# A change to a kernel

A Trainium2 kernel in Tile. Each change is traced through the code before it is run; then its result is given, and at the end why.

## The inputs

From the reference program:

~~~python
D_MODEL = 1024
BATCH = 1
SEQ = 512
DEPTH = 2
NORM_EPS = 1e-6
D_FF = 256 * ((8 * D_MODEL // 3 + 255) // 256)
CHUNK = 64
MIX_W = D_MODEL
M_DH = 64
M_W = MIX_W // 4
M_HEADS = M_W // M_DH
R_DH = 64
R_W = MIX_W // 4
R_HEADS = R_W // R_DH
ROPE_BASE = 10000.0
G_DH = 128
G_W = MIX_W - M_W - R_W
G_HEADS = G_W // G_DH
CONV_K = 4
IN_SIZES = (M_W, M_W, M_W, M_W, M_HEADS, M_HEADS,
            R_W, R_W, R_W, R_W,
            G_W, G_W, G_W, G_W, G_HEADS, G_HEADS)
IN_W = sum(IN_SIZES)
DEPTH_2 = 1
SSM_EXPAND = 2
SSM_D_INNER = SSM_EXPAND * D_MODEL
SSM_HEAD_DIM = 64
SSM_HEADS = SSM_D_INNER // SSM_HEAD_DIM
SSM_GROUPS = 4
SSM_HEADS_PER_GROUP = SSM_HEADS // SSM_GROUPS
SSM_D_STATE = 128
SSM_CONV = 4
SSM_CHUNK = 128
SSM_BC_DIM = SSM_GROUPS * SSM_D_STATE
SSM_CONV_DIM = SSM_D_INNER + 2 * SSM_BC_DIM
SSM_NORM_GROUP = SSM_D_INNER // SSM_GROUPS
SSM_DT_MIN = 0.001
SSM_DT_MAX = 0.1
LRU_WIDTH = 1280
LRU_BLOCKS = 10
LRU_BLOCK = LRU_WIDTH // LRU_BLOCKS
def setup_inputs(seed=0):
    out = dict(first_inputs(seed))
    for name, value in second_inputs(seed + 1).items():
        if name != "x":
            out[name + "_2"] = value
    return out
def setup_inputs(seed=0):
    import zlib
    import numpy as np
    out = dict(_drawn_inputs(seed))
    spreads = {}
    factors = {'m_i_bias': 64.0,
     'm_out_norm': 6.273,
     'r_out_norm': 5.619,
     'g_out_norm': 4.0,
     'ffn2_norm': 4.186,
     'ssm_conv_b_2': 3.849,
     'lru_b_r_2': 57.633,
     'lru_b_i_2': 33.076}
    for name, (base, spread) in spreads.items():
        noise = np.random.default_rng([zlib.crc32(name.encode()), seed]).standard_normal(out[name].shape)
        drawn = base * np.exp(spread * noise) if base else spread * noise
        out[name] = __import__('jax').numpy.asarray(drawn.astype(out[name].dtype))
    for name, factor in factors.items():
        out[name] = (out[name] * factor).astype(out[name].dtype)
    return out
~~~

## The kernel

This version passes the check below. Parts that the changes do not touch are left out, as marked.

~~~python
from contextlib import ExitStack
import numpy as np
import concourse.bass as bass
import concourse.tile as tile
from concourse import mybir
from concourse._compat import with_exitstack
F32 = mybir.dt.float32
F32R = mybir.dt.float32r
AF = mybir.ActivationFunctionType
ALU = mybir.AluOpType
AX = mybir.AxisListType
PE = mybir.EngineType.PE
# ... lines 13 to 15 left out
P = 128
S = 512
NT = S // P
DM = 1024
KB = DM // P
DFF = 2816
FB = DFF // P
DEPTH = 2
# ... lines 24 to 29 stand in the diff
RATE = 0.8
PACE = [0.8, 1.1, 1.0, 0.7]
LPACE = 0.8
LRU = [range(0, 4), range(4, 7), range(7, 10)]
LRU_STARTS = [0, 2, 5]
MH, MD = 4, 64
GH = 4
SH, SP_, SG, SN = 32, 64, 4, 128
# ... lines 38 to 46 left out
def column_layout():
# ... lines 48 to 52 left out
    for l in range(DEPTH):
        add(f"ffn1_{l}", KB)
        add(f"mix_{l}", KB)
        add(f"ffn2_{l}", KB)
        add(f"conv_{l}", 12 * 4)
        add(f"onorm_{l}", KB)
        add(f"rbias_{l}", 1)
    add("norm1", KB)
    add("norm2", KB)
    add("normf", KB)
    add("final", KB)
# ... lines 64 to 78 left out
    add("done", 1)
    return cols, n
COLS, NCOL = column_layout()
CONSTS = ["ident", "ones", "zmask", "causal", "blocks", "m16", "m32", "m64", "perm"]
TABLES = ["cos", "sin", "ret0", "ret1", "ret2", "ret3", "scan1", "scan2"]
def constants():
    p = np.arange(P)[:, None]
    n = np.arange(P)[None, :]
    out = {"ident": (p == n), "ones": np.ones((P, P)), "zmask": np.where(p <= n, 0.0, -BIG), "causal": p <= n}
    for s in (16, 32, 64):
        out[f"m{s}"] = ((p // s) % 2 == 1) & (n // s == p // s - 1)
    out["blocks"] = p // BS == n // BS
    half = MD // 2
    perm = np.zeros((P, P))
    for m in range(P):
        if m % MD < half:
            perm[m + half, m] = -1.0
        else:
            perm[m - half, m] = 1.0
    out["perm"] = perm
    consts = np.stack([np.asarray(out[c], np.float32) for c in CONSTS], axis=1)
    f32 = np.float32
    inv = f32(10000.0) ** (-np.arange(0, MD, 2, dtype=f32) / f32(MD))
    ang = (np.arange(S, dtype=f32)[None, :] * inv[np.arange(P) % half][:, None]).astype(np.float64)
    tabs = {"cos": np.cos(ang), "sin": np.sin(ang)}
    pos = np.arange(S)[None, :] - np.arange(P)[:, None]
    for h in range(MH):
        lg = np.float64(np.log1p(-f32(2.0) ** f32(-5 - h)).astype(f32))
        tabs[f"ret{h}"] = np.where(pos >= 0, np.exp(np.maximum(pos, 0) * lg) * MD ** -0.5, 0.0)
    chunk = (np.arange(S) % P != 0).astype(f32)
    sc = np.zeros((P, S))
    sc[ROW_F:ROW_F + 4] = 1.0
    sc[ROW_G:ROW_G + 4] = chunk
    tabs["scan1"] = sc
    sc = np.zeros((P, S))
    sc[SH:2 * SH] = chunk
    tabs["scan2"] = sc
# ... lines 116 to 134 stand in the diff
        self.cols = self.const.tile([P, NCOL], F32, name="cols")
        nc.sync.dma_start(self.cols, a["cols"])
        self.ealog = self.const.tile([P, DEPTH + 1], F32, name="ealog")
        nc.scalar.activation(self.ealog, self.cols[:, COLS["alog"]:COLS["alog"] + DEPTH + 1], AF.Exp)
        self.h = []
        for k in range(KB):
# ... lines 141 to 148 stand in the diff
        return self.cst[:, CONSTS.index(name), :]
    def cb(self, name, n=NT):
        return self.c(name).unsqueeze(1).to_broadcast([P, n, P])
    def col(self, name, i=0, rows=slice(0, P)):
        j = COLS[name] + i
        return self.cols[rows, j:j + 1]
    def slot(self, name, dt=F32, shape=(P, S)):
        return self.slots.tile(list(shape), dt, name=name, tag="s")
    def mini(self, name, n, tag=None, bufs=4):
        return self.tiny.tile([P, n], F32, name=name, tag=tag or f"t{n}", bufs=bufs)
# ... lines 159 to 176 stand in the diff
        assert o + n <= UNIT
# ... lines 178 to 187 stand in the diff
            wh, wl = self.weight(key + (k,))
            st, en = first and j == 0, last and j == len(xs) - 1
            nc.tensor.matmul(ps, lhsT=wh, rhs=xh, start=st, stop=False)
            nc.tensor.matmul(ps, lhsT=wh, rhs=xl, start=False, stop=False)
            nc.tensor.matmul(ps, lhsT=wl, rhs=xh, start=False, stop=en)
    def mm3_abreast(self, outs, xs):
        for j, x in enumerate(xs):
            for ps, key in outs:
                self.mm3(ps, key, [x], first=j == 0, last=j == len(xs) - 1)
    def split(self, src, name):
        hi, lo = self.slot(name + "h", F32R), self.slot(name + "l", F32R)
        self.nc.scalar.activation(hi, src, AF.Copy)
        self.nc.vector.tensor_tensor(lo, src, hi.bitcast(F32), ALU.subtract)
        return hi, lo
    def rsqrt(self, dst, src, scale, tmp, eps=EPS):
        nc = self.nc
        v, t, r = tmp("rv"), tmp("rt"), tmp("rr")
        nc.vector.tensor_scalar(v, src, scale, eps, ALU.mult, ALU.add)
        with self.tc.manual_schedule(engines={ACT}):
            nc.scalar.activation(t, v, AF.Ln)
            nc.scalar.activation(r, t, AF.Exp, scale=-0.5)
        nc.vector.tensor_tensor(t, r, r, ALU.mult)
        nc.vector.scalar_tensor_tensor(t, v, -0.5, t, ALU.mult, ALU.mult)
        nc.vector.scalar_tensor_tensor(dst, t, 1.5, r, ALU.add, ALU.mult)
    def rsqrt_small(self, dst, src, scale, eps, tmp):
        nc = self.nc
        v, t = tmp("rv"), tmp("rt")
        one = dst.shape[-1] == 1
        nc.vector.tensor_scalar(v, src, scale, eps, ALU.mult, ALU.add)
# ... lines 217 to 229 left out
    def silu2(self, x):
        t = self.slot("th")
        self.nc.scalar.activation(t, x, AF.Tanh, scale=0.5)
        self.nc.vector.scalar_tensor_tensor(x, t, 1.0, x, ALU.add, ALU.mult)
# ... lines 234 to 240 stand in the diff
    def squares(self, k, acc):
        nc = self.nc
        sq = self.slot("sq")
        nc.scalar.activation(sq, self.h[k], AF.Square)
        if acc is None:
            return sq
        new = self.slot("sqa")
        nc.gpsimd.tensor_tensor(new, acc, sq, ALU.add)
        return new
    def total(self, *terms):
        ps = self.ps("nps", tag="mx")
        for i, t in enumerate(terms):
            self.nc.tensor.matmul(ps, lhsT=self.c("ones"), rhs=t, start=i == 0, stop=i == len(terms) - 1)
        return ps
    def root_tok(self, row, scale=1.0 / DM, eps=EPS):
# ... lines 256 to 259 left out
        nc.vector.tensor_reduce(t, v3(d), AX.X, ALU.add)
        rt = self.mini("rtc", NT, tag="rtc", bufs=2)
        self.rsqrt_small(rt, t, scale, eps, lambda n: self.mini(n, NT))
        return rt
    def norm(self, gain):
        xs, acc = [], None
        for k in range(KB):
            xs.append(self.scaled(k, gain))
            acc = self.squares(k, acc)
        r, ps = self.slot("R"), self.total(acc)
        self.rsqrt(r, ps, 1.0 / DM, self.slot)
        return xs, r, ps
    def norm_of_norm(self, gain1, gain2):
        nc = self.nc
        xs, acc1, acc2 = [], None, None
        for k in range(KB):
            acc1 = self.squares(k, acc1)
            nc.scalar.activation(self.h[k], self.h[k], AF.Copy, scale=self.col(gain1, k))
            xs.append(self.scaled(k, gain2))
            acc2 = self.squares(k, acc2)
        r, v = self.slot("R"), self.slot("v2")
        ps1, ps2 = self.total(acc1), self.total(acc2)
        nc.vector.tensor_scalar(v, ps1, EPS / DM, EPS * EPS, ALU.mult, ALU.add)
        nc.vector.scalar_tensor_tensor(v, ps2, 1.0 / DM, v, ALU.mult, ALU.add)
        self.rsqrt(r, v, 1.0, self.slot, eps=0.0)
        return xs, r, v, ps1
    def first_root(self, m):
        nc = self.nc
        r = self.slot("R1")
        self.rsqrt(r, m.ps1, 1.0 / DM, self.slot)
        yield
        for k in range(KB):
            nc.gpsimd.tensor_tensor(self.h[k], self.h[k], r, ALU.mult)
    def by_token(self, m, *args):
# ... lines 294 to 329 stand in the diff
        return ps
    def tok_step(self, out, key, xs, j):
        nc = self.nc
        k, xh, xl = xs[j]
        wh, wl = self.weight(key + (k,), 4)
        for t in range(NT):
            sl = slice(t * P, (t + 1) * P)
            nc.tensor.matmul(out[t], lhsT=xh[:, sl], rhs=wh, start=j == 0, stop=False)
            nc.tensor.matmul(out[t], lhsT=xl[:, sl], rhs=wh, start=False, stop=False)
            nc.tensor.matmul(out[t], lhsT=xh[:, sl], rhs=wl, start=False, stop=j == len(xs) - 1)
    def transpose4(self, src, name):
        ps = self.ps(name, (P, NT, P), tag="mx")
        for t in range(NT):
            self.nc.tensor.transpose(ps[:, t], src[:, t * P:(t + 1) * P], self.c("ident"))
        return ps
    def softplus(self, t, tmp):
# ... lines 346 to 348 left out
        nc.scalar.activation(e, e, AF.Exp, scale=-1.0)
        nc.vector.tensor_scalar(w, e, 1.0, None, ALU.add)
        yield
        with self.tc.manual_schedule(engines={ACT}):
            nc.scalar.activation(l, w, AF.Ln)
            nc.vector.scalar_tensor_tensor(w, w, 1.0, e, ALU.subtract, ALU.subtract)
            nc.scalar.activation(e, l, AF.Exp, scale=-1.0)
        yield
        nc.vector.tensor_tensor(w, w, e, ALU.mult)
        nc.vector.tensor_tensor(l, l, w, ALU.subtract)
# ... lines 359 to 361 left out
    def conv(self, ps, r, wname, wi, bias=None):
        nc = self.nc
        x = self.slot("cpad", shape=(P, S + 4))
        nc.gpsimd.memset(x[:, 0:4], 0.0)
        nc.vector.tensor_tensor(x[:, 4:], ps, r, ALU.mult)
        acc = self.slot("cacc")
        w = lambda j: self.col(wname, wi * 4 + j)
        if bias is None:
            nc.scalar.activation(acc, x[:, 4:], AF.Copy, scale=w(3))
        else:
            nc.scalar.activation(acc, x[:, 4:], AF.Identity, scale=w(3), bias=bias)
        for j in (2, 1, 0):
            nc.vector.scalar_tensor_tensor(acc, x[:, 1 + j:1 + j + S], w(j), acc, ALU.mult, ALU.add)
        return acc
# ... lines 376 to 379 left out
    def finish(self, psT, gain, gate, out, j):
        y = self.slot("yf")
        self.nc.vector.scalar_tensor_tensor(y, psT, gain, gate, ALU.mult, ALU.mult)
        out.append((j,) + self.split(y, "y"))
    def fill(self, n=1):
        self.due += n * self.pace
        n = int(self.due)
        self.due -= n
# ... lines 388 to 394 left out
    def drain(self, gen=None):
        while self.queue and (gen is None or any(g is gen for g in self.queue)):
            self.advance(1)
    def lockstep(self, gens, starts=None, fills=None):
        gens = list(zip(starts or [0] * len(gens), gens))
        i = 0
        while gens:
# ... lines 402 to 408 stand in the diff
        ps = self.proj(("small", l), xs)
        self.lockstep([self.rows1(m, ps), self.by_token(m, total), self.values(m)])
        self.queue = [self.retention(m), self.mlstm(m)]
# ... lines 412 to 417 stand in the diff
        for b in blocks[:wave]:
            pds[b] = self.ps("pd")
            self.mm3(pds[b], key + (b,), y[:-late], last=False)
        for b in blocks:
            first = b not in pds
            if first:
                pds[b] = self.ps("pd")
            self.mm3(pds[b], key + (b,), y if first else y[-late:], first=first)
            yield b, pds[b]
    def rows1(self, m, ps):
# ... lines 428 to 430 left out
        nc.vector.tensor_scalar(t, t, self.col(f"rbias_{l}"), self.col("rsign"), ALU.add, ALU.mult)
# ... lines 432 to 434 left out
        nc.vector.tensor_scalar(mul, self.ealog[:, l:l + 1], self.col("rneg_g"), self.col("rneg"), ALU.mult, ALU.add)
# ... lines 436 to 441 left out
        m.drow = self.dram.tile([P, S], F32, name="drow", tag="drow")
        nc.sync.dma_start(m.drow, rows)
        yield
        tok = self.slot("rowT", shape=(P, NT, P))
        nc.vector.tensor_copy(tok, self.transpose4(rows, "rowT"))
        tcol = lambda row, n=4: tok[:, :, row:row + n]
        tiny = lambda name: self.tiny.tile([P, NT, 4], F32, name=name, tag=name, bufs=2)
# ... lines 449 to 453 left out
        nc.vector.tensor_tensor(m.aj, tcol(ROW_I), tcol(ROW_F), ALU.subtract)
# ... lines 455 to 459 left out
    def gate(self, m, key):
        ps = self.proj(key, m.xs)
        g = self.slot("gate")
# ... lines 463 to 465 left out
    def delta(self, m, h):
# ... lines 467 to 469 left out
        by = lambda t: t.unsqueeze(2).to_broadcast([P, NT, P])
        mini = lambda name: self.mini(name, NT, tag="d" + name, bufs=4)
        def mm4(name, a, b):
            ps = self.ps(name, (P, NT, P), tag="mx")
# ... lines 474 to 520 left out
        nc.vector.tensor_tensor(v3(d), v3(aT), self.cb("blocks"), ALU.mult)
# ... lines 522 to 525 left out
        A, X, t = sq3(ax[:, 0:BS * BS]), sq3(ax[:, BS * BS:2 * BS * BS]), sq3(tmp[:, 0:BS * BS])
# ... lines 527 to 539 left out
        for j in range(BS - 1):
            n, w = BS - 1 - j, j + 1
            col, row = A[:, j, w:].unsqueeze(2), X[:, j, 0:w].unsqueeze(1)
# ... lines 543 to 557 left out
        for s in (16, 32, 64):
# ... lines 559 to 569 left out
            if s == 16:
                gate = self.gate(m, ("gz", l, h))
# ... lines 572 to 576 left out
        for c in range(NT):
            with self.tc.manual_schedule(engines={PE}):
                pu = self.ps("pu", (P, P), tag="mx")
# ... lines 580 to 636 left out
        ps = self.ps("pv", (d, S), tag="mx")
# ... lines 638 to 641 left out
        ps = self.ps("pvt", (P, NT, d), tag="mx")
# ... lines 643 to 648 left out
        ps = self.transpose4(yt, "yT")
# ... lines 650 to 656 left out
        m.V = []
        for t, ps in enumerate(out):
# ... lines 659 to 664 left out
    def mlstm(self, m):
# ... lines 666 to 668 left out
        for h in range(MH):
            b, half = divmod(h, 2)
# ... lines 671 to 680 left out
            A = fb
# ... lines 682 to 705 left out
            num = self.weighted(w, [v[:, h * (MD + 1):(h + 1) * (MD + 1)] for v in m.V], MD + 1)
# ... lines 707 to 711 left out
            nc.vector.tensor_tensor(v3(yt)[:, :, half * MD:(half + 1) * MD], num[:, :, 0:MD], s.unsqueeze(2).to_broadcast([P, NT, MD]), ALU.mult)
            yield
            if half:
                ps = self.proj(("mo", l, b), m.xs)
                gate = self.slot("gate")
                nc.vector.tensor_tensor(gate, ps, r, ALU.mult)
                nc.scalar.activation(gate, gate, AF.Tanh, scale=0.5)
                nc.gpsimd.tensor_scalar(gate, gate, 1.0, 0.5, ALU.add, ALU.mult)
                self.by_pair(m, yt, b, b, gate)
                yield
    def retention(self, m):
# ... lines 723 to 725 left out
        for b in range(2):
            for name in ("rk", "rq"):
# ... lines 728 to 731 left out
                pr = self.ps("rot", tag="mx")
# ... lines 733 to 743 left out
            for half in range(2):
                h = 2 * b + half
# ... lines 746 to 750 left out
                w = self.scores(k[half], q, fn)
                yield
                v0 = MH * (MD + 1) + h * MD
                num = self.weighted(w, [v[:, v0:v0 + MD] for v in m.V], MD)
                s = self.norm_scale(num, NT, MD, half=True)
                nc.vector.tensor_tensor(v3(yt)[:, :, half * MD:(half + 1) * MD], num, s.unsqueeze(2).to_broadcast([P, NT, MD]), ALU.mult)
                yield
# ... lines 758 to 764 stand in the diff
        m.gb = self.tiny.tile([P, 16], F32, name="gb", tag="gb", bufs=1)
        nc.vector.tensor_scalar(m.gb, self.cols[:, COLS["gbias"]:COLS["gbias"] + 16], 0.5, None, ALU.mult)
        ps = self.proj(("dt",), xs)
        groups = [self.ssd_group(m, g) for g in range(SG)]
        for d in groups:
            d.z = self.ssd_z(m, d)
        self.lockstep([self.rows2(m, ps), self.by_token(m, v, 1.0, 0.0), groups[0].z])
        gates, decay = self.gates(m, 1), self.lru_decay(m)
        self.queue = [self.first_root(m), decay, gates]
        for _ in self.ssd_proj(m, groups[0]):
            self.fill(1)
        self.drain(decay)
        self.advance(2)
        self.lockstep([self.ssd_prep(m, groups[0], 0)])
        for g, d in enumerate(groups):
            nxt = groups[g + 1] if g + 1 < SG else None
            last = self.ssd_proj(m, nxt) if nxt else self.lru_proj(m, range(4))
            self.queue = [last] + ([nxt.z] if nxt else [])
            if g:
                self.queue.append(self.ssd_out(m, groups[g - 1]))
            self.queue.append(gates)
            self.pace, self.due = PACE[g], 0.0
            end = self.ssd(m, d, nxt, last)
        def finish():
            yield from end
            self.queue += [self.ssd_out(m, groups[-1]), self.gates(m, 0)]
        self.drain(last)
        yl = []
        self.pace = LPACE
        self.lockstep([finish()] + [self.lru(m, b, yl) for b in LRU], [2] + LRU_STARTS)
        self.pace = 1.0
        self.drain()
        mix = []
        for j, ps in self.out_proj(("w_out_lru",), yl, range(KB)):
            t = self.slot("mixt")
            nc.vector.scalar_tensor_tensor(t, m.gl[j], 1.0, ps, ALU.add, ALU.mult)
# ... lines 801 to 806 stand in the diff
    def rows2(self, m, ps):
        nc = self.nc
        t = self.slot("rowt")
        nc.vector.tensor_tensor(t, ps, m.r, ALU.mult)
        nc.vector.tensor_scalar(t, t, self.col("dtb"), None, ALU.add)
# ... lines 812 to 814 left out
        nc.vector.tensor_scalar(mul, self.ealog[:, DEPTH:], self.col("dneg"), self.col("done"), ALU.mult, ALU.add)
# ... lines 816 to 820 left out
        m.drow = self.dram.tile([P, S], F32, name="drow", tag="drow")
        nc.sync.dma_start(m.drow, rows)
        yield
        m.tok = tok = self.slot("rowT", shape=(P, NT, P))
# ... lines 825 to 829 left out
    def ssd_group(self, m, g):
        d = type("Group", (), dict(g=g, x={}, z=None, zt=[], st=None, y=None, chunk={}))
        return d
    def ssd_proj(self, m, d):
        g = d.g
        for name, key, i in [("B", ("B", g), 16 + g), ("C", ("C", g), 20 + g)] + [(b, ("xs", 4 * g + b), 4 * g + b) for b in range(4)]:
            ps = self.proj(key, m.xs)
            d.x[name] = self.conv(ps, m.r, "sconv", i, bias=self.col("sconvb", i))
            self.silu2(d.x[name])
            yield
    def ssd_z(self, m, d):
        out = [self.ps("pt") for _ in range(NT)]
        for kk in range(KB):
# ... lines 843 to 845 left out
        for t, ps in enumerate(out):
            a = self.slot("z")
            self.nc.scalar.activation(a, ps, AF.Tanh, scale=m.rth[:, t:t + 1])
            self.nc.gpsimd.tensor_scalar(a, a, 1.0, m.rth[:, t:t + 1], ALU.add, ALU.mult)
            self.nc.vector.tensor_tensor(a, ps, a, ALU.mult)
            d.zt.append(a)
    def ssd_out(self, m, d):
        nc = self.nc
        for j in range(KB):
            ps = self.ps("pd")
            self.mm3(ps, ("w_out_ssm", j), d.y)
            if m.acc[j] is None:
                m.acc[j] = self.slot("acc")
                nc.vector.tensor_copy(m.acc[j], ps)
# ... lines 860 to 863 left out
    def ssd_prep(self, m, d, c):
        nc, g = self.nc, d.g
        R = SH // SG
# ... lines 867 to 885 left out
        nc.scalar.activation(v3(xt), px, AF.Copy, scale=0.5)
# ... lines 887 to 893 left out
        if c < NT - 1:
# ... lines 895 to 898 left out
            xe = self.slot("xe")
# ... lines 900 to 920 left out
    def ssd_main(self, m, d, c):
        nc, g = self.nc, d.g
        R = SH // SG
# ... lines 924 to 934 left out
        pd = self.ps("pdg", tag="mx")
# ... lines 936 to 944 left out
        nc.scalar.activation(sq, xt, AF.Copy, scale=s)
        yield
        yield
        py = self.transpose4(sq, "pyT")
# ... lines 949 to 953 left out
        for b in range(4):
            _, yh, yl = d.y[b]
            nc.scalar.activation(yh[:, sl], yf[:, b * P:(b + 1) * P], AF.Copy)
            nc.vector.tensor_tensor(yl[:, sl], yf[:, b * P:(b + 1) * P], yh[:, sl].bitcast(F32), ALU.subtract)
    def ssd(self, m, d, nxt, last):
# ... lines 959 to 969 left out
        if nxt:
            self.drain(last)
            self.lockstep([self.ssd_prep(m, nxt, 0), main[-1]])
            self.drain(nxt.z)
# ... lines 974 to 1007 left out
    def lru(self, m, blocks, out):
# ... lines 1009 to 1014 left out
        for b in blocks:
# ... lines 1016 to 1028 left out
            nc.scalar.activation(th, rg, AF.Tanh, scale=m.hc[:, b:b + 1], bias=m.hc[:, b:b + 1])
            nc.gpsimd.tensor_scalar(th, th, 1e-37, 2.0, ALU.max, ALU.min)
            nc.scalar.activation(rg, rg, AF.Exp, scale=m.cc[:, b:b + 1], bias=m.cc[:, b:b + 1])
            gts[b] = rg, ig, th
            yield
        with self.tc.manual_schedule(engines={ACT}):
            for b in blocks:
                nc.scalar.activation(gts[b][2], gts[b][2], AF.Ln)
            for b in blocks:
                nc.scalar.activation(gts[b][2], gts[b][2], AF.Exp, scale=0.5, bias=m.lq)
        yield
        for b in blocks:
# ... lines 1041 to 1051 left out
            nc.scalar.activation(w, w, AF.Tanh, scale=float(np.sqrt(2.0 / np.pi)))
            nc.vector.scalar_tensor_tensor(w, w, 1.0, t, ALU.add, ALU.mult)
            nc.vector.tensor_tensor(hs, hs, w, ALU.mult)
            out.append((b,) + self.split(hs, "yl"))
            yield
    def final(self, gain):
        nc = self.nc
        acc = None
        for k in range(KB - 1):
            acc = self.squares(k, acc)
        terms = [acc, self.squares(KB - 1, None)]
        tot = self.ps("tot", (P, NT), tag="mx")
        for t in range(NT):
            for i, sq in enumerate(terms):
                nc.tensor.matmul(tot[:, t:t + 1], lhsT=sq[:, t * P:(t + 1) * P], rhs=self.c("ones")[:, 0:1], start=i == 0, stop=i == 1)
        rt = self.mini("rtc", NT, tag="rtc", bufs=2)
        self.rsqrt_small(rt, tot, 1.0 / DM, EPS, lambda n: self.mini(n, NT))
        for k in range(KB):
            nc.scalar.activation(self.h[k], self.h[k], AF.Copy, scale=self.col(gain, k))
        for i in range(2):
            for t in range(NT):
                ps = self.ps("hT", (P, 4, P), tag=("mm", "mx")[i])
                for k in range(4):
                    nc.tensor.transpose(ps[:, k], self.h[4 * i + k][:, t * P:(t + 1) * P], self.c("ident"))
                y = self.slot("y")
                v = y.rearrange("p (k n) -> p k n", k=4)
                if t % 2:
                    nc.scalar.activation(v, ps, AF.Copy, scale=rt[:, t:t + 1])
                else:
# ... lines 1081 to 1112 stand in the diff
    if n == "small":
        _, l, k = key
        t = np.zeros((P, P), np.float32)
        for row, name in ((ROW_I, "mi"), (ROW_F, "mf"), (ROW_G, "ga"), (ROW_B, "gb")):
            t[:, row:row + 4] = block(i["w_in"][l], k, OFF[name], 4)
        return t
    if n == "mvrv":
        _, l, k, j = key
        return block(i["w_in"][l], k, OFF["mv" if j < 2 else "rv"] + (j % 2) * P)
    if n in OFF:
        _, l, m, k = key
        return block(i["w_in"][l], k, OFF[n] + m * P)
    if n == "dt":
        t = np.zeros((P, P), np.float32)
        t[:, 0:SH] = t[:, SH:2 * SH] = block(i["w_in_2"][0], key[1], OFF2["dt"], SH)
        return t
    if n == "z":
        _, g, k, j = key
        return block(i["w_in_2"][0], k, OFF2["z"] + (4 * g + j) * P)
    if n in OFF2:
        _, m, k = key
        return block(i["w_in_2"][0], k, OFF2[n] + m * P)
    if n in ("lwr", "lwi"):
        return i["lru_w_r_2" if n == "lwr" else "lru_w_i_2"][0][key[1]]
    if n in ("w_out_ssm", "w_out_lru", "w_out2"):
        _, m, k = key
        return block(i[{"w_out_ssm": "w_out_ssm_2", "w_out_lru": "w_out_lru_2", "w_out2": "w_out_2"}[n]][0], k, m * P)
    _, l, m, k = key
    if n == "down2":
        return block(i["w_ffn_out_2"][0], k, m * P)
    return block(i["w_ffn_in_2"][0], k, (m if n == "gate2" else FB + m) * P)
def pack_columns(i):
    c = np.zeros((P, NCOL), np.float32)
    def put(name, v):
        v = np.asarray(v, np.float32)
        c[:, COLS[name]:COLS[name] + v.shape[0]] = v.T
    def rows(name, at, v, j=0):
        c[at:at + len(v), COLS[name] + j] = v
    blk = lambda v: np.asarray(v).reshape(-1, P)
    taps = lambda w: np.asarray(w).reshape(4, -1, P).transpose(1, 0, 2).reshape(-1, P)
    for l in range(DEPTH):
        put(f"ffn1_{l}", blk(i["ffn1_norm"][l]))
        put(f"mix_{l}", blk(i["mix_norm"][l]))
        put(f"ffn2_{l}", blk(i["ffn2_norm"][l]))
        put(f"conv_{l}", taps(i["g_conv"][l]))
        put(f"onorm_{l}", np.concatenate([blk(i[n][l]) for n in ("m_out_norm", "r_out_norm", "g_out_norm")]))
# ... lines 1159 to 1162 left out
    put("final", blk(i["final_norm"]))
    put("norm1", blk(i["norm1_w_2"][0]))
    put("norm2", blk(i["norm2_w_2"][0]))
    put("normf", blk(i["norm_f_w_2"]))
# ... lines 1167 to 1178 left out
    one = np.ones(4, np.float32)
    c[:, COLS["rsign"]] = 1.0
    rows("rsign", ROW_F, -one)
    rows("rsign", ROW_B, -one)
    rows("rneg", ROW_F, -one)
    rows("rneg", ROW_B, -one)
    rows("rneg_g", ROW_G, -one)
# ... lines 1186 to 1201 stand in the diff
        "dskip": np.repeat(i["ssm_d_2"][0], SP_).reshape(SG, -1).copy(),
    }
    nc = bacc.Bacc("TRN2", target_bir_lowering=False, num_devices=1)
# ... lines 1205 to 1214 stand in the diff
~~~

## The check

Each version is built for the chip and then run in the instruction-level simulator with its race detector on. The run must end, and the outputs must be finite and agree with the reference within bounds. A version can fail by a data race, a semaphore race, a deadlock, NaN or inf, wrong values, a read of memory that it has not written, or a refusal by the build. The simulator fills memory that was never written with NaN and refuses most reads of bytes that still belong to an earlier tile. Tile gives a tile its slot at its first write; tiles of one tag take their slots in the order in which the code first writes them, while other ready work may be reordered; a deadlock over slots is found when the kernel is built.

## Change 1, to the kernel above

~~~diff
--- before.py
+++ after.py
@@ -24,6 +24,14 @@
 EPS = 1e-6
 BIG = 1e30
 UNIT = 8
+SLOTS = 63
+WBUFS = 12
+WSPARE = 4
+HT = S // 2
+ENDS = (3, 7)
+LEAD = 8
+MIX1, MIX2 = 328, 912
+FFNS = [(tuple(f"ffn{i}_w_{w}" for w in ("gate", "up", "down")), l) for l in range(2) for i in (1, 2)] + [(("gate2", "up2", "down2"), 0)]
 BS = 16
 NB = P // BS
 STARTS = [0, 6, 10, 14]
@@ -116,19 +124,19 @@
     tables = np.stack([np.asarray(tabs[t], f32) for t in TABLES])
     return np.ascontiguousarray(consts), np.ascontiguousarray(tables)
 class Builder:
-    def __init__(self, ctx, tc, a, out, parts=None):
+    def __init__(self, ctx, tc, a, out):
         self.tc, self.nc, self.a, self.out = tc, tc.nc, a, out
         self.keys = []
         self.units = {}
-        self.n_units = a["ws"].shape[0]
-        self.parts = parts
+        self.quads, self.stage, self.first = [], 0, None
+        self.planned = self.bound = 0
         nc = self.nc
         pool = lambda n, b, **k: ctx.enter_context(tc.tile_pool(name=n, bufs=b, **k))
         self.const = pool("const", 1)
         self.hpool = pool("h", 1)
-        self.wpool = pool("w", 2)
+        self.wpool = pool("w", WBUFS)
         self.queue, self.pace, self.due = [], 1.0, 0.0
-        self.slots = pool("slots", 71)
+        self.slots = pool("slots", SLOTS)
         self.tiny = pool("tiny", 4)
         self.psum = pool("psum", 1, space=bass.MemoryType.PSUM)
         self.dram = pool("dram", 2, space=bass.MemoryType.DRAM)
@@ -141,8 +149,8 @@
             t = self.hpool.tile([P, S], F32, name=f"h{k}")
             nc.sync.dma_start(t, a["xT"][:, k])
             self.h.append(t)
-            if k in (0, 2, 4):
-                self.load_unit(k // 2)
+            if k == 1:
+                self.ahead()
         self.cst = self.const.tile([P, len(CONSTS), P], F32, name="cst")
         nc.sync.dma_start(self.cst, a["consts"])
     def c(self, name):
@@ -159,18 +167,25 @@
     def ps(self, name, shape=(P, S), tag="mm"):
         bufs = 4
         return self.psum.tile(list(shape), F32, name=name, tag=tag, bufs=bufs)
+    def wtile(self, name, dt=F32):
+        return self.wpool.tile([P, UNIT * P], dt, name=name, tag="w")
+    def parts_of(self, src):
+        hi, lo = self.wtile("whi", F32R), self.wtile("wlo", F32R)
+        self.nc.scalar.activation(hi, src, AF.Copy)
+        self.nc.vector.tensor_tensor(lo, src, hi.bitcast(F32), ALU.subtract)
+        return hi, lo
     def load_unit(self, u):
-        if u in self.units or u >= self.n_units:
+        if u in self.units or u >= self.bound:
             return
-        nc = self.nc
-        raw = self.wpool.tile([P, UNIT * P], F32, name="wraw", tag="wraw", bufs=2)
-        nc.sync.dma_start(raw, self.a["ws"][u])
-        hi = self.wpool.tile([P, UNIT, P], F32R, name="whi", tag="whi", bufs=3)
-        lo = self.wpool.tile([P, UNIT, P], F32R, name="wlo", tag="wlo", bufs=3)
-        f = lambda t: t.rearrange("p a b -> p (a b)")
-        nc.scalar.activation(f(hi), raw, AF.Copy)
-        nc.vector.tensor_tensor(f(lo), raw, f(hi).bitcast(F32), ALU.subtract)
-        self.units[u] = (hi, lo)
+        raw = self.wtile("wraw")
+        self.nc.sync.dma_start(raw, self.a["ws"][u])
+        self.units[u] = self.parts_of(raw)
+    def stream(self, tiles):
+        self.planned += tiles
+        self.bound = -(-self.planned // UNIT)
+    def begin(self, tiles):
+        self.stream(tiles)
+        self.load_unit(self.planned // UNIT - tiles // UNIT)
     def weight(self, key, n=1):
         i = len(self.keys)
         u, o = divmod(i, UNIT)
@@ -178,10 +193,10 @@
         self.load_unit(u)
         self.load_unit(u + 1)
         hi, lo = self.units[u]
+        self.units = {i: t for i, t in self.units.items() if i >= u}
         for j in range(n):
             self.keys.append(key + (j,) if n > 1 else key)
-        f = lambda t: t[:, o:o + n].rearrange("p a b -> p (a b)")
-        return f(hi), f(lo)
+        return hi[:, o * P:(o + n) * P], lo[:, o * P:(o + n) * P]
     def mm3(self, ps, key, xs, first=True, last=True):
         nc = self.nc
         for j, (k, xh, xl) in enumerate(xs):
@@ -234,7 +249,11 @@
     def scaled(self, k, gain):
         nc = self.nc
         h, g = self.h[k], self.col(gain, k)
-        hi, lo = self.slot("xh", F32R), self.slot("xl", F32R)
+        if k < WSPARE:
+            x = self.wtile("x", F32R)
+            hi, lo = x[:, 0:S], x[:, S:]
+        else:
+            hi, lo = self.slot("xh", F32R), self.slot("xl", F32R)
         nc.scalar.activation(hi, h, AF.Copy, scale=g)
         nc.vector.scalar_tensor_tensor(lo, h, g, hi.bitcast(F32), ALU.mult, ALU.subtract)
         return k, hi, lo
@@ -294,36 +313,176 @@
         m.rt, m.rth = self.root_tok(*args), self.mini("rth", NT, tag="rth", bufs=2)
         self.nc.vector.tensor_scalar(m.rth, m.rt, 0.5, None, ALU.mult)
         yield
-    def ffn(self, gain, names, l, factor):
-        nc = self.nc
-        xs, r, _ = self.norm(gain)
-        half = FB // 2
-        for f0 in (0, half):
-            hid = []
-            ahead = {}
-            if f0 == 0:
-                for f in range(2):
-                    ahead[f] = self.ps("pg"), self.ps("pu", tag="mx")
-                self.mm3_abreast([(ahead[f][i], (names[i], l, f)) for f in range(2) for i in range(2)], xs)
-            for f in range(f0, f0 + half):
-                if f in ahead:
-                    pg, pu = ahead[f]
-                else:
-                    pg, pu = self.ps("pg"), self.ps("pu", tag="mx")
-                    self.mm3(pg, (names[0], l, f), xs)
-                    self.mm3(pu, (names[1], l, f), xs)
-                g, u = self.slot("g"), self.slot("u")
-                nc.vector.tensor_tensor(g, pg, r, ALU.mult)
-                nc.vector.tensor_tensor(u, pu, r, ALU.mult)
-                s = self.slot("sg")
-                nc.scalar.activation(s, g, AF.Silu)
-                y = self.slot("hid")
-                nc.vector.tensor_tensor(y, s, u, ALU.mult)
-                hid.append((f,) + self.split(y, "hid"))
-            for m in range(KB):
-                pd = self.ps("pd", tag=("mm", "mx")[m % 2])
-                self.mm3(pd, (names[2], l, m), hid)
-                nc.vector.scalar_tensor_tensor(self.h[m], pd, factor, self.h[m], ALU.mult, ALU.add)
+    def load_quad(self, key):
+        nc, q = self.nc, len(self.quads)
+        self.quads.append(key)
+        src = self.a["wq"][q]
+        w = type("Quad", (), dict(sums=self.wtile("wsum"), a11=self.slot("wa"), rest=self.wtile("wrest"), part={}))
+        nc.sync.dma_start(w.sums, src[:, 0:1024])
+        nc.sync.dma_start(w.a11, src[:, 0:512])
+        nc.sync.dma_start(w.rest, src[:, 1024:2048])
+        nc.gpsimd.dma_start(w.sums, src[:, 512:1536], accum_op=ALU.add)
+        return w
+    def prepare(self, w, p):
+        nc = self.nc
+        if p in w.part:
+            return
+        lo, hi = slice(0, 512), slice(512, 1024)
+        if p == "a":
+            w.part["a"] = self.split(w.a11, "wa")
+        elif p in "ce":
+            t = self.parts_of(w.sums)
+            w.part["e"], w.part["c"] = [x[:, lo] for x in t], [x[:, hi] for x in t]
+        elif p == "b":
+            w.part["b"] = self.split(w.rest[:, hi], "wb")
+        elif p == "d":
+            w.s2 = self.slot("ws")
+            nc.gpsimd.tensor_tensor(w.s2, w.sums[:, lo], w.rest[:, lo], ALU.add)
+            w.part["d"] = self.split(w.s2, "wd")
+        else:
+            self.prepare(w, "b")
+            self.prepare(w, "d")
+            nc.vector.tensor_tensor(w.rest[:, hi], w.rest[:, hi], w.s2, ALU.add)
+            t = self.parts_of(w.rest)
+            w.part["g"], w.part["f"] = [x[:, lo] for x in t], [x[:, hi] for x in t]
+    def split_to(self, out, src):
+        hi, lo = out
+        self.nc.scalar.activation(hi, src, AF.Copy)
+        self.nc.vector.tensor_tensor(lo, src, hi.bitcast(F32), ALU.subtract)
+    def halves(self, gain):
+        nc = self.nc
+        lo, hi = slice(0, HT), slice(HT, S)
+        xs, acc = [], None
+        for i in range(KB // 2):
+            x = {}
+            if i % 2 == 0:
+                b11 = self.slot("bh", F32R), self.slot("bl", F32R)
+            xe, xo, n, t = (self.slot(v) for v in ("xe", "xo", "n", "t"))
+            nn, tt, bb = ((self.slot(v + "h", F32R), self.slot(v + "l", F32R)) for v in ("n", "t", "b"))
+            x["a"] = [v[:, (lo, hi)[i % 2]] for v in b11]
+            x["c"], x["d"] = ([v[:, s] for v in nn] for s in (lo, hi))
+            x["e"], x["g"] = ([v[:, s] for v in tt] for s in (lo, hi))
+            x["b"], x["f"] = ([v[:, s] for v in bb] for s in (lo, hi))
+            nc.scalar.activation(xe, self.h[2 * i], AF.Copy, scale=self.col(gain, 2 * i))
+            acc = self.squares(2 * i, acc)
+            self.split_to(x["a"], xe[:, lo])
+            nc.vector.tensor_tensor(n[:, lo], xe[:, lo], xe[:, hi], ALU.subtract)
+            self.split_to(x["c"], n[:, lo])
+            nc.scalar.activation(xo, self.h[2 * i + 1], AF.Copy, scale=self.col(gain, 2 * i + 1))
+            acc = self.squares(2 * i + 1, acc)
+            nc.vector.scalar_tensor_tensor(n[:, hi], n[:, lo], -1.0, xo[:, hi], ALU.mult, ALU.subtract)
+            self.split_to(x["d"], n[:, hi])
+            self.split_to(bb, xo)
+            nc.vector.tensor_tensor(t[:, lo], xo[:, hi], xe[:, hi], ALU.subtract)
+            nc.vector.scalar_tensor_tensor(t[:, hi], n[:, hi], -1.0, xo[:, lo], ALU.mult, ALU.subtract)
+            self.split_to(tt, t)
+            xs.append(x)
+        return xs, acc
+    def product(self, m, p, xs):
+        nc = self.nc
+        self.prepare(m.w, p)
+        wh, wl = m.w.part[p]
+        bank = "X" if p in "adeg" else "W" if p in "cf" else "V"
+        if p in "acb":
+            m.ps[bank] = self.ps(f"p{bank}", tag="mm" if bank == "X" else "mx")
+        X, W, V = (m.ps[b][:, 0:HT] if b in m.ps else None for b in "XWV")
+        ps = m.ps[bank][:, 0:HT]
+        for j, x in enumerate(xs):
+            xh, xl = x[p]
+            for i, (a, b) in enumerate(((wh, xh), (wh, xl), (wl, xh))):
+                nc.tensor.matmul(ps, lhsT=a[:, j * P:(j + 1) * P], rhs=b, start=p in "acb" and j + i == 0,
+                                 stop=j == len(xs) - 1 and i == 2, skip_group_check=True)
+        lo, hi = slice(0, HT), slice(HT, S)
+        if p == "a":
+            m.snap = self.slot("snap")
+            nc.scalar.activation(m.snap[:, lo], X, AF.Copy)
+        elif p == "d":
+            nc.scalar.activation(m.snap[:, hi], X, AF.Copy)
+        elif p == "b":
+            m.o = [self.slot("o"), self.slot("o")]
+            nc.vector.tensor_tensor(m.o[0][:, lo], V, m.snap[:, lo], ALU.add)
+        elif p == "c":
+            m.o2 = self.slot("oq")
+            nc.scalar.activation(m.o2[:, hi], W, AF.Copy)
+        elif p == "e":
+            nc.vector.tensor_tensor(m.o2[:, hi], X, m.o2[:, hi], ALU.add)
+        elif p == "f":
+            nc.vector.tensor_tensor(m.o[0][:, hi], W, m.snap[:, hi], ALU.add)
+            nc.vector.tensor_tensor(m.o[0], m.o[0], m.r, ALU.mult)
+        elif p == "g":
+            o = m.o[1]
+            nc.vector.scalar_tensor_tensor(o[:, lo], X, -1.0, m.r[:, lo], ALU.mult, ALU.mult)
+            nc.vector.scalar_tensor_tensor(o[:, hi], m.o2[:, hi], -1.0, m.r[:, hi], ALU.mult, ALU.mult)
+    def steps(self, n):
+        s = lambda *t: [(i, p) for i, ps in t for p in ps]
+        yield s((0, "ac"), (1, "ac"), (0, "db"), (1, "d"), (0, "e"))
+        yield s((2, "ac"), (0, "fg"), (1, "eb"), (2, "d"), (1, "fg"))
+        for i in range(3, n):
+            yield s((i, "ac"), (i - 1, "eb"), (i, "d"), (i - 1, "fg"))
+        yield s((n - 1, "be"))
+        yield s((n - 1, "fg"))
+    def ahead(self):
+        names, l = FFNS[self.stage]
+        self.stage += 1
+        self.first = [self.load_quad((names[i], l, 0)) for i in range(2)]
+        for p in "ac":
+            for w in self.first:
+                self.prepare(w, p)
+    def ffn(self, gain, names, l, factor, nxt):
+        nc = self.nc
+        n = 2 * (FB // 2)
+        pairs = [type("Pair", (), dict(key=(names[i % 2], l, i // 2), ps={}, w=None)) for i in range(n)]
+        for m, w in zip(pairs, self.first):
+            m.w = w
+        self.first = None
+        steps = list(self.steps(n))
+        flat = [t for s in steps for t in s]
+        xs, acc = self.halves(gain)
+        done, hid, part, due = 0, [], [], None
+        def down(blocks, ks, first=True, last=True):
+            for mm in blocks:
+                if first:
+                    pds[mm] = self.ps("pd", tag=("mm", "mx")[mm % 2])
+                self.mm3(pds[mm], (names[2], l, mm), ks, first=first, last=last)
+                if last:
+                    nc.vector.scalar_tensor_tensor(self.h[mm], pds[mm], factor, self.h[mm], ALU.mult, ALU.add)
+        pds = {}
+        for k, step in enumerate(steps):
+            for i, p in step:
+                for j, q in flat[done:done + LEAD]:
+                    if pairs[j].w is None:
+                        pairs[j].w = self.load_quad(pairs[j].key)
+                    self.prepare(pairs[j].w, q)
+                if done == 4:
+                    r = self.slot("R")
+                    self.rsqrt(r, self.total(acc), 1.0 / DM, self.slot)
+                    for m in pairs:
+                        m.r = r
+                done += 1
+                m = pairs[i]
+                self.product(m, p, xs)
+                if p == "g" and i % 2 == 0:
+                    for o in m.o:
+                        nc.scalar.activation(o, o, AF.Silu)
+                elif p == "g":
+                    for j, (g, u) in enumerate(zip(pairs[i - 1].o, m.o)):
+                        nc.vector.tensor_tensor(g, g, u, ALU.mult)
+                        hid.append((i - 1 + j,) + self.split(g, "hid"))
+                    if i // 2 in ENDS:
+                        part, hid, due = hid, [], k + 2
+            if due is not None and k == due - 1 or k == len(steps) - 2:
+                self.stream(KB * (len(part) if k == due - 1 else len(hid) + 2))
+                self.load_unit(len(self.keys) // UNIT)
+            if k == due:
+                down(range(KB), part)
+                part = []
+            if k == len(steps) - 2:
+                early = list(hid)
+                down([0], early, last=False)
+        down(range(1, 4), early, last=False)
+        down(range(4), hid[len(early):], first=False)
+        nxt()
+        down(range(4, KB), hid)
     def proj(self, key, xs):
         ps = self.ps("pj")
         self.mm3(ps, key, xs)
@@ -402,7 +561,7 @@
             gens = [(s, g) for s, g in gens if s > i or next(g, "end") != "end"]
             self.fill(fills(i) if fills else 1)
             i += 1
-    def mixer1(self, l):
+    def mixer1(self, l, nxt):
         nc = self.nc
         xs, r, total = self.norm(f"mix_{l}")
         m = type("Mix", (), dict(l=l, xs=xs, r=r, y=[]))
@@ -412,6 +571,8 @@
         self.lockstep([self.delta(m, h) for h in range(GH)], STARTS, lambda i: int((i + 1) * RATE) - int(i * RATE))
         self.drain()
         for mm, pd in self.out_proj(("w_out", l), m.y, range(KB)):
+            if mm == 2:
+                nxt()
             nc.vector.tensor_tensor(self.h[mm], pd, self.h[mm], ALU.add)
     def out_proj(self, key, y, blocks, late=2, wave=4):
         blocks, pds = list(blocks), {}
@@ -758,7 +919,7 @@
             gate = self.gate(m, ("rg", l, b))
             self.by_pair(m, yt, b, 2 + b, gate)
             yield
-    def mixer2(self):
+    def mixer2(self, after):
         nc = self.nc
         xs, r, v, ps1 = self.norm_of_norm("final", "norm1")
         m = type("Mix", (), dict(xs=xs, r=r, ps1=ps1, acc=[None] * KB, u={}, gl=[]))
@@ -801,6 +962,8 @@
             nc.gpsimd.tensor_tensor(t, t, m.acc[j], ALU.add)
             mix.append((j,) + self.split(t, "mix"))
         for j in range(KB):
+            if j == 4:
+                after()
             ps = self.ps("pd")
             self.mm3(ps, ("w_out2", j), mix)
             nc.vector.scalar_tensor_tensor(self.h[j], ps, 0.5, self.h[j], ALU.mult, ALU.add)
@@ -1081,32 +1244,28 @@
                     nc.vector.tensor_scalar(v, ps, rt[:, t:t + 1], None, ALU.mult)
                 nc.sync.dma_start(self.out[t * P:(t + 1) * P, i * S:(i + 1) * S], y)
     def build(self):
-        run = lambda n: self.parts is None or n in self.parts
+        last = lambda: None
+        mix1 = lambda: self.begin(MIX1)
         for l in range(DEPTH):
-            if run(f"ffn1_{l}"):
-                self.ffn(f"ffn1_{l}", ("ffn1_w_gate", "ffn1_w_up", "ffn1_w_down"), l, 0.5)
-            if run(f"mix_{l}"):
-                self.mixer1(l)
-            if run(f"ffn2_{l}"):
-                self.ffn(f"ffn2_{l}", ("ffn2_w_gate", "ffn2_w_up", "ffn2_w_down"), l, 0.5)
-        if run("mix2"):
-            self.mixer2()
-        if run("ffn"):
-            self.ffn("norm2", ("gate2", "up2", "down2"), 0, 1.0)
-        if run("final2"):
-            self.final("normf")
-        else:
-            for k in range(KB):
-                self.nc.sync.dma_start(self.out[:, k], self.h[k])
+            names = lambda i: tuple(f"ffn{i}_w_{w}" for w in ("gate", "up", "down"))
+            self.ffn(f"ffn1_{l}", names(1), l, 0.5, mix1)
+            self.mixer1(l, self.ahead)
+            self.ffn(f"ffn2_{l}", names(2), l, 0.5, self.ahead if l == 0 else lambda: self.begin(MIX2))
+        self.mixer2(self.ahead)
+        self.keys += [("pad",)] * (-len(self.keys) % UNIT)
+        self.ffn("norm2", ("gate2", "up2", "down2"), 0, 1.0, last)
+        self.final("normf")
 @with_exitstack
-def tile_blocks(ctx: ExitStack, tc: tile.TileContext, a, out, parts=None):
-    b = Builder(ctx, tc, a, out, parts)
+def tile_blocks(ctx: ExitStack, tc: tile.TileContext, a, out):
+    b = Builder(ctx, tc, a, out)
     b.build()
-    return b.keys
+    return b.keys, b.quads
 def block(w, k, c, n=P):
     return w[k * P:(k + 1) * P, c:c + n]
 def weight_tile(i, key):
     n = key[0]
+    if n == "pad":
+        return np.zeros((P, P), np.float32)
     if n in ("ffn1_w_gate", "ffn1_w_up", "ffn1_w_down", "ffn2_w_gate", "ffn2_w_up", "ffn2_w_down", "w_out"):
         _, l, m, k = key
         return block(i[n][l], k, m * P)
@@ -1186,16 +1345,21 @@
     rows("dneg", SH, -np.ones(SH, np.float32))
     rows("done", 0, np.ones(SH, np.float32))
     return c
-N_TILES = 4204
+N_TILES = 2 * MIX1 + MIX2 + 5 * FB * KB
+N_QUADS = 5 * FB
+def quad_row(i, key):
+    name, l, f = key
+    return np.concatenate([weight_tile(i, (name, l, 2 * f + m, k + 2 * j)) for m, k in ((0, 0), (1, 0), (1, 1), (0, 1)) for j in range(KB // 2)], axis=1)
 def kernel(**inputs):
     import concourse.bacc as bacc
     from concourse.bass_utils import run_bass_kernel_spmd
     i = {k: np.asarray(v) for k, v in inputs.items()}
-    n_units = -(-N_TILES // UNIT)
+    n_units = N_TILES // UNIT
     consts, tables = constants()
     arrays = {
         "xT": np.ascontiguousarray(i["x"][0].T.reshape(KB, P, S).transpose(1, 0, 2)),
         "ws": np.zeros((n_units, P, UNIT * P), np.float32),
+        "wq": np.zeros((N_QUADS, P, 2 * UNIT * P), np.float32),
         "cols": pack_columns(i),
         "consts": consts,
         "tables": tables,
@@ -1205,10 +1369,12 @@
     aps = {n: nc.dram_tensor(n, a.shape, F32, kind="ExternalInput").ap() for n, a in arrays.items()}
     out = nc.dram_tensor("out", (S, DM), F32, kind="ExternalOutput").ap()
     with tile.TileContext(nc) as tc:
-        keys = tile_blocks(tc, aps, out)
-    assert len(keys) == N_TILES, len(keys)
+        keys, quads = tile_blocks(tc, aps, out)
+    assert len(keys) == N_TILES and len(quads) == N_QUADS, (len(keys), len(quads))
     for j, key in enumerate(keys):
         u, o = divmod(j, UNIT)
         arrays["ws"][u, :, o * P:(o + 1) * P] = weight_tile(i, key)
+    for q, key in enumerate(quads):
+        arrays["wq"][q] = quad_row(i, key)
     r = run_bass_kernel_spmd(nc, [arrays], core_ids=[0])
     return r.results[0]["out"][None]
~~~

### Trace

1. Hunks, in order.
 - Constants: `SLOTS = 63`, `WBUFS = 12`, `HT = 256`, `ENDS`, `LEAD = 8`, `MIX1`, `MIX2`, and `FFNS`, the order of the five FFNs.
 - `__init__`: tag "w" has 12 buffers, tag "s" drops from 71 to 63; `ahead()` runs after `h1`.
 - `wtile`, `parts_of`, `load_unit`, `stream`, `begin`: raw, hi and lo share tag "w"; `bound` limits prefetch.
 - `weight`: old units are dropped, flat slices returned.
 - `scaled`: for k < 4, hi and lo share one "w" tile.
 - `ffn`: gate/up become seven half-size products (`load_quad`, `prepare`, `halves`, `product`, `steps`), PSUM tags "mm" (X) and "mx" (W, V); `down` runs in three portions.
 - Mixers: callbacks in the output projections.
 - `build`, `weight_tile`, `quad_row`, `kernel`: packing, padding, counts, the new input `wq`.

2. Algebra. With Amk (m output block, k even/odd input block), a `wq` row is A00|A10|A11|A01. `sums` starts as A00|A10; the accumulating DMA adds A10|A11, giving e = A00+A10 and c = A10+A11. `rest` is A11|A01. s2 = A00+A10+A11; f = A01+s2; g = A11; b = A01. Inputs, with B0x from `xe` and B1x from `xo`: a = B00, c = B00-B01, d = B01-B00-B11, e = B11-B01, g = B00-B01+B11-B10, b = B10, f = B11.
 - V + snap lo = A01·B10 + A00·B00 = C00.
 - W(c+f) + snap hi(a+d): B00 cancels, B01 keeps A00, B11 keeps A01. This is C01.
 - X(a+d+e) + c: B00 cancels, B01 gives -A10, B11 gives -A11. This is -C11, negated in "g".
 - X(a+d+e+g): B00 gives -A10, B10 gives -A11, the rest cancels. This is -C10, negated.
 The result is right. `quad_row` uses input block `k + 2 * j`, matching `h[2 * i]` and `h[2 * i + 1]`.

3. Do the PSUM flags keep the sums? `start` is true only for "acb" at `j + i == 0`. X takes a, then d, e, g without start; W takes c then f; V only b. Each bank is one tile, so no other start clears it while open. The Trainium skill's PSUM page says `last_mm` has no effect and that synchronised reads inside a group are allowed. Tile orders the snapshot before the next write. Closed.

4. Order within a pair. Step 0: 0a 0c 1a 1c 0d 0b 1d 0e. Step 1: 2a 2c 0f 0g 1e 1b 2d 1f 1g. Middle: i a,c; i-1 e,b; i d; i-1 f,g. Last: 21 b,e; 21 f,g. Always d precedes e, b and d precede f, and e precedes g. `snap` lo comes from a and hi from d; `o2` uses only its hi half, written at c; `o[0]` lo is written at b, hi at f, before the full multiply; `o[1]` gets both halves at g before Silu. `m.r` is set at `done == 4`, before the first f at done 10. No unwritten byte is read.

5. Legality. Each Vector instruction has at most one PSUM operand (V with snap, X with o2, W with snap, X with r). GpSimd's add reads `sums` and `rest`, both SBUF. The accumulating DMA is on `nc.gpsimd`, where the Trainium skill's DMA page places accumulate. That page also warns that an accumulate beside another access needs a wait: it writes the same tile `w.sums` as the sync DMA, so Tile orders the two, and the later readers. Moving operands are 256 columns.

6. Weight counts. There are 23 steps. Pair p (p ≥ 2) finishes at k = p, so pair 7 gives due 9 and pair 15 gives due 17. `stream` gets 64 at k=8, 64 at k=16, and at k=21 8·(4+2)=48: 176 = 22·8. The last portion consumes 4+12+8+24 = 48. Mixer 1: 8+32+48+48+128+64 = 328. The old 4204 less 5·528 less 656 gives 908 for mixer 2; `pad` adds 4 to reach 912. All starts are unit aligned, so `self.units[u]` exists. Quads: 5·22 = 110. `ahead` is called at init, mixer1(0), ffn2_0, mixer1(1), mixer2, matching `FFNS`.

7. Tag "s", live tiles in code order. `halves` keeps 4·6 + 4 = 28; R makes 29. In the step at due 9, 16 slots hold the down inputs. Starting with 11 others (wa 2, wb 2, ws 1, wd 2, snap, oq, gate o 2), a step peaks when ws and wd of the next quad arrive: 17. Total 62 of 63. After g it is 29+20+9 = 58. The next portion has the same count and the last holds fewer hidden blocks. It fits.

8. Tag "w". In a middle step at the prep of (i+1,c): quad i+1 has 4 (sums, rest, hi, lo), quad i has ce 2 and rest 1, quad i-1 has e 2 and fg 2: 11. At k=9 a down unit loaded at k=8 adds 2: 13 of 12. Is that a deadlock?

9. The 13th tile is the lo of (i+1, ce). It waits for a release. The product (i-1,e) releases two; its parts, inputs and X bank all exist already, and nothing between needs the blocked lo. Since other ready work may pass, it runs and frees them. Thereafter the f prep needs 3+5+2+2 = 12, which fits. During `down`, 7 for quads plus 2 for the current unit plus raw, hi, lo is 12. The start has the same shape at done 11: the prep of 3c reaches 13, and 0g, whose parts exist, frees two.

10. The callbacks. In mixer 1 at mm==2, units hold 4 and `ahead` adds 8: 12. Block 4 then loads unit 5 while unit 4 is live: 8+2+3 = 13. Unit 4's matmuls are exactly block 4's and do not need unit 5, so they free the slot. ffn2_0 after 24 tiles, and mixer 2 at j==4 (offset 876), behave alike. Mixers otherwise use 4 x tiles plus 5: 9.

11. PSUM slots. "mx" in a step holds W of i-1, W of i and V: 3, with `nps` at most 4. "mm" holds two X. Down blocks are 0 and 2 in "mm", 1 and 3 in "mx", with one X and one W still open at most. No cycle.

12. Space. The padded slot is at least 2064 bytes: 8 fewer saves at least 16512. Weights go from 8·4096 to 12·4096, adding 16384. The total does not grow. Mixers lose 8 slots and `scaled` moves 8 x tiles to "w"; the mixers' full live count rests on left-out lines, though xs are still read through the gates.

13. Values. `h` is squared and copied in `halves` before `down` adds to it. The extra sums of the seven-product form cost some rounding, with hi/lo splits taken after each sum; a modest loss.

14. Weighing. No certain fault. The riskiest access is the thirteenth "w" tile at k=9, closed by `self.product(m, p, xs)` for (i-1,e), which needs nothing blocked. Residual doubt lies in slot tightness inside the mixers and in rounding. Forecast: it passes.

Verdict before the run: it passes the check (chance of passing: 80 in 100).

### Result

The version passed the check. It also gave the right result on a Trainium2 chip.

## Why change 1 passed

A near version deadlocked:

~~~text
DeadlockException: Deadlock detected!
Tile xe_25034 (needed by I-25035, InstTensorTensor from kernel.py::1058) is waiting for a slot of tag 's' of pool 'slots' (bufs=63); all of that tag's slots are held by Bt_24943, R_22483, acc_24724, acc_24739, acc_24760, acc_24775, acc_24828, acc_24843, acc_24864, acc_24879, cacc_24172, cacc_24231, cacc_24273, cacc_24342, cacc_24411, cacc_24470, csb_24952, csb_24953, csb_25010, csb_25011, dskip_24950, gr_23021, gr_23097, gr_23131, gr_23165, gr_23235, gr_23285, gr_23319, gr_23994, rowT_22722, st_24981, xd_24967, xd_25025, xh_22386, xh_22397, xh_22410, xh_22423, xh_22436, xh_22449, xh_22462, xh_ [cut]
[cut]
~~~

From that version to this one:

~~~diff
--- before.py
+++ after.py
@@ -27,4 +27,5 @@
 SLOTS = 63
 WBUFS = 12
+WSPARE = 4
 HT = S // 2
 ENDS = (3, 7)
@@ -249,5 +250,9 @@
         nc = self.nc
         h, g = self.h[k], self.col(gain, k)
-        hi, lo = self.slot("xh", F32R), self.slot("xl", F32R)
+        if k < WSPARE:
+            x = self.wtile("x", F32R)
+            hi, lo = x[:, 0:S], x[:, S:]
+        else:
+            hi, lo = self.slot("xh", F32R), self.slot("xl", F32R)
         nc.scalar.activation(hi, h, AF.Copy, scale=g)
         nc.vector.scalar_tensor_tensor(lo, h, g, hi.bitcast(F32), ALU.mult, ALU.subtract)
~~~

The place most likely to break is tag "s", cut from 71 to `SLOTS = 63`. In the mixers the scaled inputs stay live while gates and projections read `m.xs`. The version before the change passed with 71 slots, holding all 16 of these halves in "s". The change removes 8 slots, and `if k < WSPARE:` moves 8 halves out: k = 0 to 3, hi and lo, as `x[:, 0:S]` and `x[:, S:]` of four "w" tiles. The other tiles of the mixers therefore have as much room as before.

The near version differs only in these lines and puts all 16 halves in "s". Its message shows `xe` waiting for a slot of tag 's' (bufs=63), with at least seven `xh` tiles among the printed holders, beside `acc`, `cacc` and `gr`, so it stopped in the second mixer. The list is cut, so the whole cycle is not printed.

The moved tiles also fit where they went: 4 of the 12 "w" buffers, leaving 8, while the weight stream needs 5 (a live pair plus raw, hi and lo). The FFN arithmetic closes too: the seven products rebuild all four output quarters. The deciding rule, that a tile waits until one of its tag's buffers is released, comes from the message and the code.

The trace in hindsight. The forecast was right. The message singles out step 12, which set "Mixers lose 8 slots" against the 8 moved tiles but left the live count open because lines are left out. Step 14 then ranked the thirteenth "w" tile above it, although the near version broke on tag "s".

Two counts are off without moving the verdict. Step 6's "Pair p (p ≥ 2) finishes at k = p" fails for pair 21, whose "fg" stands in the last step, k = 22; the due steps 9 and 17 hold. Step 7's "17" holds in code order, with wd of quad i still held when ws and wd of quad i+1 arrive, so the total is 62 of 63 and fits. Step 11's two X are three in step 1, where 2a opens its X before 0g has read the X of pair 0; four buffers hold them. Step 13's "a modest loss" was an estimate. Step 9's 13 recounts as 4 + 3 + 4 + 2, and 0g frees two. The pass settles the mixers' slot fit, the waits of steps 9 and 10, and the rounding on these inputs.

To carry over. When a pool tag loses buffers, set the loss against the long-lived tiles moved to another tag in the phase with the most live tiles, and check that the receiving tag still fits its own peak.
